# A change to a kernel

A Trainium2 kernel in Tile. Each change is traced through the code before it is run; then its result is given, and at the end why.

## The inputs

From the reference program:

~~~python
D_MODEL = 1024
BATCH = 1
SEQ = 1024
DEPTH = 1
MEM_LEN = 256
HEAD_DIM = 64
NSA_HEADS = 8
NSA_GROUPS = 2
NSA_HPG = NSA_HEADS // NSA_GROUPS
NSA_WIDTH = NSA_HEADS * HEAD_DIM
KV_WIDTH = NSA_GROUPS * HEAD_DIM
CMP_BLOCK = 32
CMP_STRIDE = 16
CMP_HIDDEN = 256
SLC_BLOCK = 64
SLC_TOPK = 16
WINDOW = 512
NSA_Q_BLOCK = 64
FORCE = 1e6
CONV_WIDTH = 512
CONV_KSIZE = 31
MEM_HEADS = 4
MEM_HEAD_DIM = 128
MEM_WIDTH = MEM_HEADS * MEM_HEAD_DIM
N_BRANCH = 3
D_FF = -(-8 * D_MODEL // (3 * 256)) * 256
IN_COLS = NSA_WIDTH + 6 * KV_WIDTH + 3 * NSA_HEADS + 2 * CONV_WIDTH + MEM_WIDTH + N_BRANCH * D_MODEL
RMS_EPS = 1e-6
LN_EPS = 1e-5
kernel_name = "nsa_conformer_memxattn_gated_hybrid"
_drawn_inputs = setup_inputs
def setup_inputs(seed: int = 0) -> dict:
    key = jax.random.key(seed)
    k = jax.random.split(key, 24)
    f32 = jnp.float32
    L = DEPTH
    def nrm(kk, shape, fan_in):
        return jax.random.normal(kk, shape, f32) * (fan_in ** -0.5)
    def gain(kk, shape):
        return 1.0 + 0.02 * jax.random.normal(kk, shape, f32)
    def small(kk, shape):
        return 0.01 * jax.random.normal(kk, shape, f32)
    return {
        "x": jax.random.normal(k[0], (BATCH, SEQ, D_MODEL), f32),
        "mem": jax.random.normal(k[1], (BATCH, MEM_LEN, D_MODEL), f32),
        "norm_mix": gain(k[2], (L, D_MODEL)),
        "w_in": nrm(k[3], (L, D_MODEL, IN_COLS), D_MODEL),
        "nsa_qk_norm": gain(k[4], (L, 4, HEAD_DIM)),
        "cmp_pos": 2.0 * small(k[5], (L, 2, CMP_BLOCK, HEAD_DIM)),
        "cmp_w1": nrm(k[6], (L, 2, CMP_BLOCK * HEAD_DIM, CMP_HIDDEN), CMP_BLOCK * HEAD_DIM),
        "cmp_w2": nrm(k[7], (L, 2, CMP_HIDDEN, HEAD_DIM), CMP_HIDDEN),
        "w_nsa_out": nrm(k[8], (L, NSA_WIDTH, D_MODEL), NSA_WIDTH),
        "conv_w": nrm(k[9], (L, CONV_KSIZE, 1, CONV_WIDTH), CONV_KSIZE),
        "conv_b": small(k[10], (L, CONV_WIDTH)),
        "conv_ln_g": gain(k[11], (L, CONV_WIDTH)),
        "conv_ln_b": small(k[12], (L, CONV_WIDTH)),
        "w_conv_out": nrm(k[13], (L, CONV_WIDTH, D_MODEL), CONV_WIDTH),
        "norm_mem": gain(k[14], (L, D_MODEL)),
        "w_mem_kv": nrm(k[15], (L, D_MODEL, 2 * MEM_WIDTH), D_MODEL),
        "mem_qk_norm": gain(k[16], (L, 2, MEM_HEAD_DIM)),
        "w_mem_out": nrm(k[17], (L, MEM_WIDTH, D_MODEL), MEM_WIDTH),
        "w_out": nrm(k[18], (L, D_MODEL, D_MODEL), D_MODEL),
        "norm_ffn": gain(k[19], (L, D_MODEL)),
        "w_gate": nrm(k[20], (L, D_MODEL, D_FF), D_MODEL),
        "w_up": nrm(k[21], (L, D_MODEL, D_FF), D_MODEL),
        "w_down": nrm(k[22], (L, D_FF, D_MODEL), D_FF),
    }
def setup_inputs(seed=0):
    import zlib
    import numpy as np
    out = dict(_drawn_inputs(seed))
    spreads = {}
    factors = {'norm_mix': 6.408,
     'nsa_qk_norm': 8.0,
     'cmp_pos': 31.723,
     'conv_b': 39.999,
     'conv_ln_g': 32.906,
     'conv_ln_b': 182.206,
     'norm_mem': 8.0,
     'mem_qk_norm': 8.0,
     'norm_ffn': 14.336}
    for name, (base, spread) in spreads.items():
        noise = np.random.default_rng([zlib.crc32(name.encode()), seed]).standard_normal(out[name].shape)
        drawn = base * np.exp(spread * noise) if base else spread * noise
        out[name] = __import__('jax').numpy.asarray(drawn.astype(out[name].dtype))
    for name, factor in factors.items():
        out[name] = (out[name] * factor).astype(out[name].dtype)
    return out
~~~

## The kernel

This version passes the check below. Parts that the changes do not touch are left out, as marked.

~~~python
from contextlib import ExitStack
import concourse.bass as bass
import concourse.tile as tile
from concourse import mybir
from concourse.masks import make_identity
from concourse._compat import with_exitstack
F32 = mybir.dt.float32
F32R = mybir.dt.float32r
BF16 = mybir.dt.bfloat16
AF = mybir.ActivationFunctionType
OP = mybir.AluOpType
AX = mybir.AxisListType
PSUM = bass.MemoryType.PSUM
DRAM = bass.MemoryType.DRAM
P = 128
S = 1024
D = 1024
NT = S // P
KT = D // P
FF = 2816
MEM = 256
NEG = -1.0e30
BIG = 3.0e38
RMS_EPS = 1e-6
LN_EPS = 1e-5
C_Q, C_KC, C_VC, C_KV, C_G, C_A, C_AG, C_QM, C_GM = 0, 512, 640, 768, 1280, 1304, 1816, 2328, 2840
TAPS = 31
FILL, TAP = 2000000, 1000000
ORDER = mybir.DependencyInfo(mybir.DependencyClass.NoSync, mybir.DependencyReason.DATA)
N_EARLY = 12
WB, LAG, SPREAD = 6, 4, 97
TAP_LEAD = 12
N_MAIN, N_W, N_F = 16, 3, 2
@with_exitstack
def hybrid_layer_kernel(
    ctx: ExitStack, tc, x, mem, norm_mix, w_in, nsa_qk_norm, cmp_pos, cmp_w1, cmp_w2, w_nsa_out,
    conv_w, conv_b, conv_ln_g, conv_ln_b, w_conv_out, norm_mem, w_mem_kv, mem_qk_norm, w_mem_out,
    w_out, norm_ffn, w_gate, w_up, w_down, out,
):
    nc = tc.nc
    x, mem, out = x[0], mem[0], out[0]
    w_in, w_mem_kv, w_out = w_in[0], w_mem_kv[0], w_out[0]
    w_gate, w_up, w_down = w_gate[0], w_up[0], w_down[0]
    cp = ctx.enter_context(tc.tile_pool(name="consts", bufs=1))
    slabs = ctx.enter_context(tc.tile_pool(name="slabs", bufs=N_MAIN))
    wsp = ctx.enter_context(tc.tile_pool(name="wsp", bufs=N_W))
    wfp = ctx.enter_context(tc.tile_pool(name="wfp", bufs=N_F))
    stage = ctx.enter_context(tc.tile_pool(name="stage", bufs=2))
    t4p = ctx.enter_context(tc.tile_pool(name="t4p", bufs=4))
    t2p = ctx.enter_context(tc.tile_pool(name="t2p", bufs=6))
    fstp = ctx.enter_context(tc.tile_pool(name="fstp", bufs=1))
    fzp = ctx.enter_context(tc.tile_pool(name="fzp", bufs=2))
    smp = ctx.enter_context(tc.tile_pool(name="smp", bufs=12))
    cnt = [3, 3, 1]
    psp = [ctx.enter_context(tc.tile_pool(name=f"psp{i}", bufs=c, space=PSUM)) for i, c in enumerate(cnt)]
    pfp = ctx.enter_context(tc.tile_pool(name="pfp", bufs=8 - sum(cnt), space=PSUM))
    drp = ctx.enter_context(tc.tile_pool(name="drp", bufs=1, space=DRAM))
    count = [0]
    def nm(s):
        count[0] += 1
        return f"{s}_{count[0]}"
    def slab(shape, dt=F32R):
        return slabs.tile([P] + shape, dt, tag="slab", name=nm("slab"))
    def wslab(shape, dt=F32R):
        return wsp.tile([P] + shape, dt, tag="wsl", name=nm("wsl"))
    def fslab(shape, dt=F32R):
        return wfp.tile([P] + shape, dt, tag="fsl", name=nm("fsl"))
    turn = [0, 0, 0]
    def anyslab(shape, dt=F32R):
        turn[0] += 1
        return (fslab if turn[0] % 5 in (2, 4) else wslab)(shape, dt)
    def t4(shape, dt=F32):
        return t4p.tile([P] + shape, dt, tag="t4", name=nm("t4"))
    def t2(shape, dt=F32, p=P):
        return t2p.tile([p] + shape, dt, tag="t2", name=nm("t2"))
    def small(n):
        if n > 8:
            return smp.tile([P, n], F32, tag="smw", name=nm("smw"), bufs=3)
        return smp.tile([P, n], F32, tag="sm", name=nm("sm"))
    order = [i for j in range(max(cnt)) for i, c in enumerate(cnt) if j < c]
    def bank(shape, dt=F32, p=P, at=None):
        if at is None:
            turn[1] += 1
            at = order[turn[1] % len(order)]
        return psp[at].tile([p] + shape, dt, tag=f"ps{at}", name=nm("ps"))
    def fbank(shape, dt=F32, p=P):
        return pfp.tile([p] + shape, dt, tag="pf", name=nm("pf"))
    def anybank(shape, dt=F32, p=P):
        turn[2] += 1
        j = turn[2] % 8
        return fbank(shape, dt, p) if j == 7 else bank(shape, dt, p, order[j])
    def const(shape, dt, name, p=P):
        return cp.tile([p] + shape, dt, tag=name, name=name)
    class low:
        def __init__(self, by):
            self.by = by
        def __enter__(self):
            self.was = tc.cur_priority
            tc.cur_priority = self.was + self.by
        def __exit__(self, *a):
            tc.cur_priority = self.was
    def sub(eng, o, a, b):
        eng.tensor_tensor(o, a, b, op=OP.subtract)
    def split(hi, lo, src, eng=None):
        m = nc.scalar.copy(hi, src)
        return m, (eng or nc.vector).tensor_tensor(lo, src, hi.bitcast(F32), op=OP.subtract)
    roots = []
    def recip_rms(ss, n, eps, w):
        r = small(w)
        roots.append(nc.scalar.activation(r, ss, AF.Sqrt, scale=1.0 / n, bias=eps).ins)
        q = small(w)
        nc.vector.reciprocal(q, r)
        return q
    products = []
    def mm(o, a, b, start, stop):
        m = nc.tensor.matmul(o, a, b, start=start, stop=stop)
        n = 1
        for d in o.shape[1:]:
            n *= d
        products.append((m.ins, n if a.dtype == F32R else 4 * n))
        return m
    def mm3(o, ah, al, bh, bl, start, stop):
        first = mm(o, ah, bh, start, False)
        mm(o, ah, bl, False, False)
        mm(o, al, bh, False, stop)
        return first
    warm = small(1)
    nc.vector.memset(warm, 1.0)
    nc.scalar.activation(warm, warm, AF.Sqrt)
# ... lines 130 to 140 left out
    nc.gpsimd.affine_select(strip[:, 640:], strip[:, 640:], pattern=[[-1, P]], base=0, channel_multiplier=1,
                            compare_op=OP.is_ge, fill=NEG)
    cmask = const([NT, 64], BF16, "cmask")
    nc.gpsimd.memset(cmask, 0.0)
    nc.gpsimd.affine_select(cmask, cmask, pattern=[[P, NT], [-16, 64]], base=-31, channel_multiplier=1,
                            compare_op=OP.is_ge, fill=NEG)
    rowok = const([1], F32, "rowok")
    nc.gpsimd.memset(rowok, 1.0)
    nc.gpsimd.affine_select(rowok, rowok, pattern=[[0, 1]], base=-31, channel_multiplier=1,
                            compare_op=OP.is_ge, fill=0.0)
# ... lines 151 to 159 left out
    vcmp = const([2, P], F32R, "vcmp")
    zd = drp.tile([3, KT, P, S], F32, tag="zd", name="zd")
    ud = drp.tile([4, P, S], F32, tag="ud", name="ud")
    od = drp.tile([4, P, S], F32, tag="od", name="od")
    md = drp.tile([4, P, S], F32, tag="md", name="md")
    qraw = drp.tile([2, NT, P, 512], F32, tag="qraw", name="qraw")
    gcol = const([2 * KT], F32, "gcol")
    def follow(m, i, why):
        tc.add_manual_dep(m.ins, i.name, ORDER, reason=why)
    his = []
    def norm_row(v, after=None):
        ss = small(1)
        m = nc.scalar.activation(t2([D], BF16), v, AF.Square, accum_out=ss)
        if after is not None:
            follow(m, after, "squares between casts")
        r = recip_rms(ss, D, RMS_EPS, 1)
        nc.vector.tensor_scalar(v, v, r, None, op0=OP.mult)
    def turn_pair(src, g0, dests, after=None):
        for kp in range(4):
            b = turned_pair([src[:, tt, :] for tt in range(2)], kp, after)
            hi, lo = dests(kp)
            for kk in range(2):
                g = gcol[:, g0 + 2 * kp + kk:g0 + 2 * kp + kk + 1]
                his.append(nc.scalar.activation(hi[:, kk], b[:, kk], AF.Copy, scale=g).ins)
                nc.vector.scalar_tensor_tensor(lo[:, kk], b[:, kk], g, hi[:, kk].bitcast(F32), op0=OP.mult,
                                               op1=OP.subtract)
    def turned_pair(js, kp, after=None):
        b = bank([2, 256])
        for kk in range(2):
            k = 2 * kp + kk
            for tt in range(2):
                m = nc.tensor.transpose(b[:, kk, tt * P:(tt + 1) * P], js[tt][:, k * P:(k + 1) * P], ident)
                if after is not None:
                    follow(m, after, "tiles by turns with products")
        return b
    XN = [[None] * 4 for _ in range(2)]
    def xn(hl, k, half, a=0, b=512):
        return XN[half][k // 2][:, hl, k % 2, a:b]
    def rows2(src, r0):
        xs = slab([2, D], F32)
        for tt in range(2):
            nc.sync.dma_start(xs[:, tt, :], src[r0 + tt * P:r0 + (tt + 1) * P, :])
        return xs
    def rows_x(tp):
        for tt in range(2):
            norm_row(xin[tp][:, tt, :], his[-1] if tp else None)
    def turn_x(tp):
        half, q = tp // 2, tp % 2
        if q == 0:
            for kp in range(4):
                XN[half][kp] = slab([2, 2, 512])
        turn_pair(xin[tp], 0, lambda kp: tuple(XN[half][kp][:, hl, :, q * 256:(q + 1) * 256] for hl in range(2)),
                  products[-1][0] if tp else None)
    def unit(src, shape, alloc=wslab, eng=None, load=False):
        if alloc is fslab:
            st = fstp.tile([P] + shape, F32, tag="fst", name=nm("fst"))
        else:
            st = stage.tile([P] + shape, F32, tag="st", name=nm("st"))
        ld = nc.sync.dma_start(st, src)
        w = alloc([2] + shape)
        split(w[:, 0], w[:, 1], st, eng)
        return (w, ld.ins) if load else w
    def col_unit(w, c0, n=P, alloc=wslab, eng=None, load=False):
        return unit(w[:, c0:c0 + n].rearrange("(k p) c -> p k c", p=P), [w.shape[0] // P, n], alloc, eng,
                    load)
    def row_units(w, c0, alloc=wslab, eng=None):
        return [unit(w[u * 512:(u + 1) * 512, c0:c0 + 256].rearrange("(k p) c -> p k c", p=P), [4, 256], alloc, eng)
                for u in range(2)]
    def chan_proj(w, half, act=xn, n=P, alloc=bank):
        o = alloc([512])
        for k in range(KT):
            mm3(o[:n], w[:, 0, k, :], w[:, 1, k, :], act(0, k, half), act(1, k, half), k == 0, k == KT - 1)
        return o
    def tok_proj(ws, tp, act=xn, alloc=bank, between=None):
        o = alloc([2, 256])
        for tt in range(2):
            if tt == 1 and between is not None:
                between()
            t = 2 * tp + tt
            half, a = t // 4, (t % 4) * P
            for k in range(KT):
                w = ws[k // 4]
                mm3(o[:, tt, :], act(0, k, half, a, a + P), act(1, k, half, a, a + P), w[:, 0, k % 4, :],
                    w[:, 1, k % 4, :], k == 0, k == KT - 1)
        return o
    def wide_unit(w, c0, u, alloc=wslab):
        st = stage.tile([P, 2, 512], F32, tag="st", name=nm("st"))
        nc.sync.dma_start(st, wide_rows(w, c0, u))
        if alloc is t4:
            w_ = (t4([2, 512], F32R), t4([2, 512], F32R))
        else:
            w_ = alloc([2, 2, 512])
            w_ = (w_[:, 0], w_[:, 1])
        split(w_[0], w_[1], st)
        return w_
    def wide_rows(w, c0, u):
        return w[u * 256:(u + 1) * 256, c0:c0 + 512].rearrange("(k p) c -> p k c", p=P)
# ... lines 257 to 270 left out
    def queries(ws, t, j, stat):
        h = stat.shape[2]
        ps = wide_proj(ws, t)
        raw, sq = t2([512]), t2([h, 512 // h])
        m = nc.scalar.copy(raw, ps)
        if j == 0:
            follow(m, roots[-1], "behind the next rows' roots")
        nc.sync.dma_start(qraw[j, t], raw)
        nc.scalar.activation(sq, ps.rearrange("p (h d) -> p h d", h=h), AF.Square)
        nc.vector.tensor_reduce(stat[:, t, :], sq, axis=AX.X, op=OP.add)
    def stat_rms(stat):
        nc.scalar.activation(stat, stat, AF.Sqrt, scale=stat.shape[2] / 512.0, bias=RMS_EPS)
        nc.vector.reciprocal(stat, stat)
    def heads_norm(v, qn):
        a, h, d = v.shape[1:]
        sq = t2([a, h, d])
        nc.scalar.activation(sq, v, AF.Square)
        ss = small(a * h)
        nc.vector.tensor_reduce(ss, sq.rearrange("p a h d -> p (a h) d"), axis=AX.X, op=OP.add)
        r = recip_rms(ss, d, RMS_EPS, a * h)
        rb = r.rearrange("p (a h) -> p a h", a=a)[:, :, :, None].to_broadcast([P, a, h, d])
        nc.vector.tensor_tensor(qn, v, rb, op=OP.mult)
    def gain_mul(t, g):
        a, h, d = t.shape[1:]
        nc.vector.tensor_tensor(t, t, g[:, None, None, :].to_broadcast([P, a, h, d]), op=OP.mult)
# ... lines 296 to 344 left out
    def tap(ct, s):
        u, acc = U[ct][:, 0], U[ct][:, 1]
        if s == 0:
            return nc.vector.tensor_scalar(acc, u, cw[:, ct, 30:31], cw[:, ct, 31:32], op0=OP.mult, op1=OP.add)
        return nc.vector.scalar_tensor_tensor(acc[:, s:], u[:, :S - s], cw[:, ct, 30 - s:31 - s], acc[:, s:],
                                              op0=OP.mult, op1=OP.add)
# ... lines 351 to 363 left out
    st = stage.tile([P, KT, 24], F32, tag="st", name=nm("st"))
# ... lines 365 to 382 left out
    def compress_in(kind, c0):
# ... lines 384 to 393 left out
        AB = slab([2, 8, 2, 64], F32)
        A, B = AB[:, 0], AB[:, 1]
# ... lines 396 to 401 left out
    def compress(kind, A, B):
# ... lines 403 to 413 left out
        return hT
    def compress_out(kind, hT, after=None):
        o = bank([64])
        for j in range(2):
# ... lines 418 to 433 left out
        nc.scalar.copy(vcmp[64:], vcmp[:64].bitcast(F32))
    def turn_keys(cat, after):
        b = bank([P], F32R)
        follow(nc.tensor.transpose(b, cat.rearrange("p a d -> p (a d)"), identr), after, "turned behind products")
        nc.vector.tensor_copy(klast[:, :, 0:64], b.rearrange("p (g c) -> p g c", g=2).bitcast(F32))
# ... lines 439 to 446 left out
    MN = [slab([2, 4, 256]) for _ in range(2)]
    turn_pair(xs, KT, lambda kp: tuple(MN[kp // 2][:, hl, 2 * (kp % 2):2 * (kp % 2) + 2, :] for hl in range(2)))
    def mn(hl, k, half, a, b):
        return MN[k // 4][:, hl, k % 4, a:b]
    KM = slab([2, 4, 256])
    VM = slab([2, 2, 512])
    for hp in range(2):
# ... lines 454 to 465 left out
    for hp in range(2):
# ... lines 467 to 469 left out
    def mem_qT(hp, tp):
# ... lines 471 to 480 left out
        QM = t4([2, 2, 256], F32R)
        split(QM[:, 0], QM[:, 1], b)
        return QM
    def mem_softmax(hp, tp, QM):
        pm = t4([2, 2, 256])
        mx, nb, den, rec = small(4), small(4), small(4), small(4)
# ... lines 487 to 495 left out
        for tt in range(2):
            for h in range(2):
                j = 2 * tt + h
                nc.scalar.activation(pm[:, tt, h, :], bs[tt][:, h, :], AF.Exp, scale=msc, bias=nb[:, j:j + 1],
                                     accum_out=den[:, j:j + 1])
        nc.vector.reciprocal(rec, den)
        for tt in range(2):
            for h in range(2):
                j = 2 * tt + h
                nc.gpsimd.tensor_scalar(pm[:, tt, h, :], pm[:, tt, h, :], rec[:, j:j + 1], 1.0,
                                        op0=OP.mult, op1=OP.mult)
        return pm
    def mem_out(hp, tp, pm, after=None):
        pts = []
        for mb in range(2):
            b = bank([2, 256])
            for h in range(2):
                for tt in range(2):
                    m = nc.tensor.transpose(b[:, h, tt * P:(tt + 1) * P], pm[:, tt, h, mb * P:(mb + 1) * P], ident)
                    if after is not None:
                        follow(m, after, "last tiles behind the next products")
            ph, pl = t2([2, 256], F32R), t2([2, 256], F32R)
            split(ph, pl, b)
            pts.append((ph, pl))
        o = bank([2, 256])
        for h in range(2):
            hh = 2 * hp + h
# ... lines 523 to 529 left out
    def mem_attention(hp, ws):
        QM, pm = {0: mem_qT(hp, 0)}, {}
        for tp in range(5):
            if tp < 3:
                QM[tp + 1] = mem_qT(hp, tp + 1)
            if tp < 4:
                pm[tp] = mem_softmax(hp, tp, QM[tp])
                queries(ws, 4 * hp + tp, 1, rqn)
            if 0 < tp < 4 or tp == 4 and hp == 0:
                mem_out(hp, tp - 1, pm[tp - 1])
        return pm[3]
    ws = [wide_unit(w_in, C_Q, u, alloc=slab if u == 3 else wslab) for u in range(4)]
    mem_attention(0, ws)
    pm3 = mem_attention(1, ws)
    stat_rms(rqn)
    KSW = [slab([2, S]) for _ in range(2)]
    nc.vector.tensor_copy(KSW[0][:, :, 0:64], klast[:, :, 0:64].bitcast(F32))
    def key_cols(s, t):
        if s == 1:
            return KSW[1][:, :, t * P:(t + 1) * P]
        return klast if t == NT - 1 else KSW[0][:, :, 64 + t * P:64 + (t + 1) * P]
    VSW = [slab([NT, 2, P]) for _ in range(2)]
    ws = [wide_unit(w_in, C_KV, u, alloc=t4 if u == 3 else wslab) for u in range(4)]
    def keys(t, cat):
        b = bank([2, 2, P], F32R)
        for j in range(4):
            nc.tensor.transpose(b[:, j // 2, j % 2, :], cat[:, j].rearrange("p a d -> p (a d)"), identr)
        for s in range(2):
            nc.vector.tensor_copy(key_cols(s, t), b[:, s].bitcast(F32))
    last = None
    for t in range(NT):
        v = wide_proj(ws, t).rearrange("p (s a g d) -> p s a g d", s=2, a=2, g=2)
        if t == 0:
            mem_out(1, 3, pm3, products[-1][0])
        kn = t2([2, 2, 64])
        heads_norm(v[:, :, 0], kn)
        nc.vector.tensor_tensor(kn, kn, gn[:, 2:4, None, :].to_broadcast([P, 2, 2, 64]), op=OP.mult)
        cat = t2([4, 2, 64], F32R)
        split(cat[:, :, 0, :], cat[:, :, 1, :], kn.rearrange("p s g d -> p (s g) d"))
        for s in range(2):
            split(VSW[s][:, t, :, 0:64], VSW[s][:, t, :, 64:128], v[:, s, 1])
        if last is not None:
            keys(t - 1, last)
        last = cat
    keys(NT - 1, last)
    with low(TAP):
        along = products[first_tap:]
        total, run, j = sum(n for _, n in along), 0, 0
        for m, n in along:
            while j < len(taps) and run * (len(taps) + TAP_LEAD) >= j * total:
                tc.add_manual_dep(tap(*taps[j]).ins, m.name, ORDER, reason="taps along the projections")
                j += 1
            run += n
    for ct in range(4):
        nc.sync.dma_start(ud[ct], U[ct][:, 1])
    def balanced(n):
        return [n] if n <= 4 else [n - n // 2, n // 2]
    def softmax_tail(i, g, br, h0, den, tiles):
        n = len(tiles)
        rec = small(n)
        nc.vector.reciprocal(rec, den)
        if br == 0 and i == 0:
            nc.vector.tensor_scalar(rec, rec, rowok, None, op0=OP.mult)
        for h in range(n):
            c0 = (4 * g + h0 + h) * 3 + br
            nc.gpsimd.tensor_scalar(tiles[h], tiles[h], rec[:, h:h + 1], gsb[:, i, c0:c0 + 1], op0=OP.mult, op1=OP.mult)
    QS, OB, QN, PC, anchors = {}, {}, {}, {}, []
    def load_q(i):
        QN[i] = t2([8, 64])
        nc.sync.dma_start(QN[i].rearrange("p h d -> p (h d)"), qraw[1, i])
        nc.vector.tensor_tensor(QN[i], QN[i], rqn[:, i, :, None].to_broadcast([P, 8, 64]), op=OP.mult)
    def chunks(i, br):
        if br == 2:
            k0, out = max(0, i - 4), []
            for n in balanced(i + 1 - k0):
                out.append((KSW[1], k0 * P, 0, n))
                k0 += n
            return out
        front = i + 1 if i < 3 else (2 if i < 5 else 3)
        out, at = [(KSW[0], 0, 64, front)], front
        while at < min(i + 1, NT - 1):
            n = min(i + 1, NT - 1) - at
            out.append((KSW[0], 64 + at * P, 0, n))
            at += n
        if i == NT - 1:
            out.append((klast, 0, 0, 1))
        return out
    def scores(i, g, br, hp):
        if br == 1 and hp == 0:
            if g == 0 and i + 1 < NT:
                load_q(i + 1)
            qd = t2([4, 2, 64])
            nc.gpsimd.tensor_tensor(qd, QN[i][:, 4 * g:4 * g + 4, None, :].to_broadcast([P, 4, 2, 64]),
                                    gn[:, 0, None, None, :].to_broadcast([P, 4, 2, 64]), op=OP.mult)
            b = bank([4, P], at=1)
            for h in range(4):
                nc.tensor.transpose(b[:, h, :], qd[:, h].rearrange("p a d -> p (a d)"), ident)
            QT = stage.tile([P, 2, 4, P], F32R, tag="st", name=nm("qt"))
            split(QT[:, 0], QT[:, 1], b)
            QS[(i, g)] = QT
            pc = t2([4, 64])
            PC[(i, g)] = [pc[:, h, :] for h in range(4)]
        QT, short = QS[(i, g)], PC[(i, g)]
        nb = i + 1 - (0 if br == 1 else max(0, i - 4))
        turn[0] += 1
        pt = (wslab if turn[0] % 5 < 3 else slab)([2, S], F32)
        tiles = [pt[:, h, :nb * P] for h in range(2)]
        mn_, den = small(8), small(4)
        parts = chunks(i, br)
        for h in range(2):
            hh = 2 * hp + h
            o, last = 0, None
            for ci, (K, c0, lead, n) in enumerate(parts):
                w = lead + n * P
                b = bank([512], at=0)[:, :w]
                mm(b, QT[:, 0, hh, :], K[:, g, c0:c0 + w], True, False)
                mm(b, QT[:, 1, hh, :], K[:, g, c0:c0 + w], False, True)
                if lead:
                    a_ = mn_[:, 6 + h:7 + h]
                    nc.vector.tensor_tensor_reduce(short[hh], b[:, :lead], cmask[:, i, :], op0=OP.add, op1=OP.min,
                                                   scale=-0.125, scalar=BIG, accum_out=a_)
                    nc.scalar.activation(short[hh], short[hh], AF.Exp, scale=-1.0, bias=a_,
                                         accum_out=den[:, 2 + h:3 + h])
                if ci == len(parts) - 1:
                    m = strip[:, 768 - n * P:]
                elif br == 2:
                    m = strip[:, :n * P]
                else:
                    m = strip[:, P:(n + 1) * P]
                acc = mn_[:, 3 * h + ci:3 * h + ci + 1]
                nc.vector.tensor_tensor_reduce(tiles[h][:, o:o + n * P], b[:, lead:], m, op0=OP.add, op1=OP.min,
                                               scale=-0.125, scalar=BIG if last is None else last, accum_out=acc)
                last = acc
                o += n * P
            nc.scalar.activation(tiles[h], tiles[h], AF.Exp, scale=-1.0, bias=last, accum_out=den[:, h:h + 1])
        if br == 1:
            softmax_tail(i, g, 0, 2 * hp, den[:, 2:4], short[2 * hp:2 * hp + 2])
        softmax_tail(i, g, br, 2 * hp, den[:, 0:2], tiles)
        return tiles
    def values(u, tiles):
        i, g, br, hp = u
        if br == 0:
            OB[0] = bank([4, P], at=2)
        o = OB[0]
        if br == 0:
            b = bank([4, P], at=1)
            for h in range(4):
                nc.tensor.transpose(b[:64, h, :], tiles[h], ident)
            pt = t2([4, P], F32R)
            split(pt[:64], pt[64:], b[:64])
            m = mm(o.rearrange("p h q -> p (h q)"), vcmp[:, g, :], pt.rearrange("p h q -> p (h q)"), True, False)
            anchors.append((3, m.ins))
            return
        V = VSW[br - 1]
        k0 = 0 if br == 1 else max(0, i - 4)
        nb = i + 1 - k0
        oh = o[:, 2 * hp:2 * hp + 2, :].rearrange("p h q -> p (h q)")
        for j0 in range(0, nb, 2):
            js = range(j0, min(j0 + 2, nb))
            b = bank([2, 2, P], at=1)
            pt = t4([2, 2, 2 * P], F32R)
            for j in js:
                for h in range(2):
                    nc.tensor.transpose(b[:, j - j0, h, :], tiles[h][:, j * P:(j + 1) * P], ident)
            n = len(js)
            bv = b.rearrange("p j h q -> p j (h q)")
            split(pt[:, 0, :n], pt[:, 1, :n], bv[:, :n])
            for j in js:
                for hl in range(2):
                    m = mm(oh, V[:, k0 + j, g, :], pt[:, hl, j - j0, :], False,
                           br == 2 and hp == 1 and j == nb - 1 and hl == 1)
        anchors.append((WB + nb, m.ins))
        if br == 2 and hp == 1:
            bot = t2([2, 2, P], p=64)
            nc.scalar.copy(bot, o[64:128].rearrange("p (a b) q -> p a b q", b=2))
            oT = t2([2, P])
            for par in range(2):
                nc.vector.tensor_tensor(oT[par * 64:(par + 1) * 64],
                                        o[0:64].rearrange("p (a b) q -> p a b q", b=2)[:, :, par, :],
                                        bot[:, :, par, :], op=OP.add)
            nc.sync.dma_start(od[2 * g:2 * g + 2, :, i * P:(i + 1) * P].rearrange("h p t -> p h t"), oT)
    load_q(0)
    ahead = []
    for i in range(NT):
        for g in range(2):
            for br, hp in ((1, 0), (1, 1), (2, 0), (2, 1)):
                if len(ahead) >= LAG:
                    for u_ in ahead.pop(0):
                        values(*u_)
                now = [((i, g, br, hp), scores(i, g, br, hp))]
                if (br, hp) == (1, 0):
                    now.insert(0, ((i, g, 0, 0), PC[(i, g)]))
                ahead.append(now)
    for us_ in ahead:
        for u_ in us_:
            values(*u_)
    late = (3 * KT - N_EARLY) * 2 * KT
    total = sum(w_ for w_, _ in anchors)
    spread, run = [], 0
    for w_, ins in anchors:
        run += w_
        while len(spread) < min(late, late * run * 100 // (total * SPREAD)):
            spread.append(ins)
    with low(FILL):
        for n_ in range(3 * KT):
            b_, d_ = n_ // KT, n_ % KT
            w = col_unit(w_in, C_GM + b_ * D + d_ * P, alloc=fslab,
                         eng=nc.vector if n_ < N_EARLY else nc.gpsimd)
            for h_ in range(2):
                ps = fbank([512])
                for k in range(KT):
                    first = mm3(ps, w[:, 0, k, :], w[:, 1, k, :], xn(0, k, h_), xn(1, k, h_), k == 0, k == KT - 1)
                    j = ((n_ - N_EARLY) * 2 + h_) * KT + k
                    if j >= 0:
                        tc.add_manual_dep(first.ins, spread[j].name, ORDER, reason="spread over the attention")
                z = fzp.tile([P, 512], F32, tag="fz", name=nm("fz"))
                nc.scalar.copy(z, ps)
                nc.sync.dma_start(zd[b_, d_, :, h_ * 512:(h_ + 1) * 512], z)
    def layer_norm(units):
        U = [slab([2, S], F32) for _ in range(4)]
        for ct in range(4):
            nc.sync.dma_start(U[ct][:, 1], ud[ct])
        def sum4(part):
            for a, b_ in ((0, 1), (2, 3), (0, 2)):
                i0 = U[a][:, part] if (a, b_) != (0, 2) else U[0][:, 0]
                i1 = U[b_][:, part] if (a, b_) != (0, 2) else U[2][:, 0]
                nc.vector.tensor_tensor(U[a][:, 0], i0, i1, op=OP.add)
                yield
        halves = [slice(half * 512, (half + 1) * 512) for half in range(2)]
        yield from sum4(1)
        for c in halves:
            pm_ = anybank([512])
            mm(pm_, ones, U[0][:, 0, c], True, True)
            for ct in range(4):
                nc.vector.tensor_tensor(U[ct][:, 1, c], U[ct][:, 1, c], pm_, op=OP.subtract)
# ... lines 765 to 769 left out
        for c in halves:
            pv = anybank([512])
            mm(pv, ones, U[0][:, 0, c], True, True)
            rs = t2([512])
            nc.scalar.activation(rs, pv, AF.Sqrt, scale=1.0, bias=LN_EPS)
            nc.vector.reciprocal(rs, rs)
            yield
            for ct in range(4):
                nc.vector.tensor_tensor(U[ct][:, 1, c], U[ct][:, 1, c], rs, op=OP.mult)
                if ct % 2:
                    yield
        for ct in range(4):
            nc.scalar.activation(U[ct][:, 0], U[ct][:, 1], AF.Silu, scale=cw[:, ct, 32:33], bias=cw[:, ct, 33:34])
            w = slab([2, S])
            split(w[:, 0], w[:, 1], U[ct][:, 0])
            units.append(w)
            yield
    acc = [slab([2, S], F32) for _ in range(4)]
    MG = [[None] * 4 for _ in range(2)]
    branches = ((2, w_mem_out), (0, w_nsa_out), (1, w_conv_out))
    nxt, conv = [unit(md[k], [S], alloc=slab) for k in range(4)], []
    steps = layer_norm(conv)
    for n_, (br, wt) in enumerate(branches):
        ins = nxt
        for dp in range(4):
            w = unit(wt[0, :, dp * 256:(dp + 1) * 256].rearrange("(k p) c -> p k c", p=P), [4, 256], alloc=anyslab)
            if dp == 2 and n_ == 0:
                nxt = [unit(od[k], [S], alloc=slab) for k in range(4)]
            elif n_ == 1:
                nxt = conv
            for d_ in (2 * dp, 2 * dp + 1):
                for _ in range(n_ + 1):
                    next(steps, None)
                wc = (d_ % 2) * P
                zz = t4([S])
                nc.sync.dma_start(zz, zd[br, d_])
                nc.scalar.activation(zz, zz, AF.Sigmoid)
                for half in range(2):
# ... lines 808 to 820 left out
                    if n_ == 2:
# ... lines 822 to 824 left out
                        split(m[:, 0, d_ % 2, :], m[:, 1, d_ % 2, :], a)
    def mg(hl, k, half, a, b):
        return MG[half][k // 2][:, hl, k % 2, a:b]
    hd = drp.tile([4, P, 2, D], F32, tag="hd", name="hd")
    FH = FF // P // 2
    ad = drp.tile([FF // P, P, S], F32, tag="ad", name="ad")
    ads = drp.tile([4, FH, P, 512], F32, tag="ads", name="ads")
    def emit_act(f, half, a):
        nc.sync.dma_start(ad[f][:, half * 512:(half + 1) * 512], a)
    def left_low(f, a0, a1):
        s_ = t2([512])
        sub(nc.gpsimd, s_, a0, a1)
        nc.sync.dma_start(ads[2, f], s_)
    def left_high(f, a0, a1):
        k = f - FH
        s_ = slab([4, 512], F32)
        nc.sync.dma_start(s_[:, 0], ad[k][:, 512:])
        nc.sync.dma_start(s_[:, 1], ad[k][:, :512])
        nc.gpsimd.tensor_tensor(s_[:, 0], a1, s_[:, 0], op=OP.add)
        sub(nc.gpsimd, s_[:, 1], s_[:, 0], s_[:, 1])
        sub(nc.gpsimd, s_[:, 2], a0, s_[:, 1])
        nc.sync.dma_start(ads[0, k], s_[:, 0])
        nc.sync.dma_start(ads[1, k], s_[:, 1])
        nc.sync.dma_start(ads[3, k], s_[:, 2])
    def gate_up(f):
        return [col_unit(w, f * P, alloc=anyslab) for w in (w_gate, w_up)]
    def plain(f, half, w):
        pg = chan_proj(w[0], half, alloc=anybank)
        s_ = t2([512])
        nc.scalar.activation(s_, pg, AF.Silu)
        pu = chan_proj(w[1], half, alloc=anybank)
        nc.vector.tensor_tensor(s_, pu, s_, op=OP.mult)
        emit_act(f, half, s_)
        return s_
    T = [[None] * 2 for _ in range(4)]
    raw, held, last = [None, None], [[], []], []
    def sb_fz():
        return fzp.tile([P, 2, 256], F32, tag="fz", name=nm("fz"))
    js = [[None] * 2 for _ in range(4)]
    def scale_h(t):
        ss = small(1)
        nc.vector.tensor_tensor(ss, sq2[t][:, 0:1], sq2[t][:, 1:2], op=OP.add)
        r = recip_rms(ss, D, RMS_EPS, 1)
        js[t // 2][t % 2] = t4([D])
        nc.vector.scalar_tensor_tensor(js[t // 2][t % 2], H[t // 2][:, t % 2, :], r, gff, op0=OP.mult, op1=OP.mult)
    def norm_h(tp):
# ... lines 871 to 875 left out
        at = []
        def turned(kp):
            b = turned_pair(js[tp], kp)
            at.append(split(XN[half][kp][:, 0, :, c], XN[half][kp][:, 1, :, c], b))
            return b
        def keep(n, j, v, c=c):
            if T[n][j] is None:
                T[n][j] = slab([2, 2, 512])
            two = split(T[n][j][:, 0, :, c], T[n][j][:, 1, :, c], v)
            if last:
                for pair_ in last:
                    for m, behind in zip(two, pair_):
                        tc.add_manual_dep(m.ins, behind.ins.name, ORDER, reason="sums' parts behind the rows'")
# ... lines 889 to 915 left out
    H = [None] * 4
    gff = fstp.tile([P, D], F32, tag="fst", name="gff")
    nc.sync.dma_start(gff, norm_ffn.to_broadcast([P, D]))
    sq2 = [small(2) for _ in range(NT)]
    def out_units(c):
        return [unit(w_out[u * 256:(u + 1) * 256, c * 512:(c + 1) * 512].rearrange("(k p) c -> p k c", p=P), [2, 512],
                     alloc=anyslab) for u in range(4)]
    nxt = out_units(0)
    for c in range(2):
# ... lines 925 to 928 left out
        for t in range(NT):
            tp, tt = t // 2, t % 2
            half, a = t // 4, (t % 4) * P
            if c == 0 and tt == 0:
                H[tp] = slab([2, D], F32)
            xr = t2([512])
            nc.sync.dma_start(xr, x[t * P:(t + 1) * P, cs])
# ... lines 936 to 940 left out
            h = H[tp][:, tt, cs]
            nc.vector.tensor_tensor(h, ps, xr, op=OP.add)
            nc.scalar.activation(xr, h, AF.Square, accum_out=sq2[t][:, c:c + 1])
            if c == 1:
                if t == NT - 1:
                    w0.append(col_unit(w_up, 0, alloc=anyslab, eng=nc.gpsimd))
                scale_h(t)
                if tt == 1:
# ... lines 949 to 956 left out
    def pieces(f):
        st = []
        for w in (w_gate, w_up):
            r = stage.tile([P, 2, 4, P], F32, tag="st", name=nm("st"))
            nc.sync.dma_start(r, w[:, f * P:(f + 1) * P].rearrange("(u k p) c -> p u k c", p=P, u=2))
            st.append(r)
        g, u = st
        s12, s34 = t4([2, 4, P]), t4([2, 4, P])
        gp = nc.gpsimd
        gp.tensor_tensor(s12[:, 0], u[:, 0], u[:, 1], op=OP.add)
        sub(gp, s12[:, 1], s12[:, 0], g[:, 0])
        sub(gp, s34[:, 0], g[:, 0], u[:, 0])
        sub(gp, s34[:, 1], g[:, 1], s12[:, 1])
        if f % 2 == 0:
            A, S12, S34 = (wslab([2, 2, 4, P]) for _ in range(3))
            U = fstp.tile([P, 2, 4, P], F32R, tag="fst", name=nm("u2"))
            U = (U[:, 0], U[:, 1])
        else:
            A, S12, S34 = (al([2, 2, 4, P]) for al in (fslab, fslab, slab))
            U = tuple(fzp.tile([P, 4, P], F32R, tag="fz", name=nm("u2")) for _ in range(2))
        split(A[:, 0], A[:, 1], g)
        split(S12[:, 0], S12[:, 1], s12)
        split(U[0], U[1], u[:, 1])
        split(S34[:, 0], S34[:, 1], s34)
        return A, S12, S34, U
    def product(w, o):
        ps = anybank([512])
        for k in range(4):
            mm3(ps, w(0, k), w(1, k), o(0, k), o(1, k), k == 0, k == 3)
        return ps
    def seven(f, A, S12, S34, U):
        def wt(t, n_):
            return lambda hl, k: t[:, hl, n_, k, :]
        def xb(half, u):
            return lambda hl, k: xn(hl, 4 * u + k, half)
        def ts(n_):
            return lambda hl, k: T[n_][k // 2][:, hl, k % 2, :]
        def plus(o, a_, b_):
            nc.vector.tensor_tensor(o, a_, b_, op=OP.add)
        p1, c11, u4, c22, c21 = (t2([512]) for _ in range(5))
        nc.scalar.copy(p1, product(wt(A, 0), xb(0, 0)))
        plus(c11, product(wt(A, 1), xb(0, 1)), p1)
        nc.scalar.activation(c11, c11, AF.Silu)
        plus(p1, product(wt(S12, 1), ts(1)), p1)
        p5 = product(wt(S12, 0), ts(0))
        plus(u4, p5, p1)
        plus(u4, product(wt(S34, 1), xb(1, 1)), u4)
        nc.scalar.activation(u4, u4, AF.Silu)
        plus(p1, product(wt(S34, 0), ts(2)), p1)
        plus(c22, p5, p1)
        nc.gpsimd.tensor_tensor(u4, u4, c22, op=OP.mult)
        emit_act(f, 1, u4)
        plus(c21, product(lambda hl, k: U[hl][:, k, :], ts(3)), p1)
        nc.gpsimd.tensor_tensor(c11, c11, c21, op=OP.mult)
        emit_act(f, 0, c11)
        (left_low if f < FH else left_high)(f, c11, u4)
    w = pieces(1)
    for f in range(1, FF // P):
        nxt = pieces(f + 1) if f + 1 < FF // P else None
        seven(f, *w)
        w = nxt
    cols = [slice(0, 512), slice(512, 1024)]
    chain = [slab([2, 2, 512], F32) for _ in range((FH + 1) // 2)]
    pools = ([0, 0, 0, 2], [1, 1, 1, None])
    X, Y = [[fbank([512]) if i is None else bank([512], at=i) for i in at] for at in pools]
    H = [slab([2, D], F32) for _ in range(4)]
    def ch(k):
        return chain[k // 2][:, k % 2]
    def src2():
        turn[0] += 1
        if turn[0] % 3:
            return t4([2, 512])
        return stage.tile([P, 2, 512], F32, tag="st", name=nm("st"))
    def wq(k, kh, dh):
        f = kh * FH + k
        return w_down[f * P:(f + 1) * P, cols[dh]]
    def aq(k, th, kh):
        return ad[kh * FH + k][:, cols[th]]
    def pair(dst, left, right):
        nc.sync.dma_start(dst[:, 0], left)
        nc.sync.dma_start(dst[:, 1], right)
        return dst
    def one(src):
        r = t2([512])
        nc.sync.dma_start(r, src)
        return r
    def p1(k):
        if k in (3, 5, 7, 9):
            tp = (k - 3) // 2
            nc.sync.dma_start(H[tp], hd[tp])
        return pair(src2(), aq(k, 0, 0), wq(k, 0, 0))
    def p5(k):
        c = pair(ch(k), ads[0, k], wq(k, 0, 1))
        sub(nc.vector, c[:, 1], c[:, 1], one(wq(k, 0, 0)))
        return c
    def p6(k):
        c = ch(k)
        nc.sync.dma_start(c[:, 0], ads[1, k])
        sub(nc.vector, c[:, 1], one(wq(k, 1, 1)), c[:, 1])
        return c
    def p3(k):
        return pair(src2(), ads[3, k], wq(k, 1, 1))
    def p7(k):
        c = pair(src2(), ads[2, k], wq(k, 1, 1))
        sub(nc.vector, c[:, 1], c[:, 1], one(wq(k, 0, 1)))
        return c
    def p2(k):
        return pair(src2(), aq(k, 0, 1), wq(k, 1, 0))
    def p4(k):
        c = pair(src2(), aq(k, 1, 1), wq(k, 1, 0))
        sub(nc.vector, c[:, 1], c[:, 1], ch(k)[:, 1])
        return c
    def product(B, srcs, start, last=False):
        def operand(k):
            s_ = srcs(k)
            o = anyslab([2, 2, 512])
            split(o[:, 0], o[:, 1], s_)
            return o
        def run(k, t, o):
            r = slice(t * P, (t + 1) * P)
            ah, al, bh, bl = o[:, 0, 0, r], o[:, 1, 0, r], o[:, 0, 1], o[:, 1, 1]
            for j, (a_, b_) in enumerate(((ah, bh), (ah, bl), (al, bh))):
                nc.tensor.matmul(B[t], a_, b_, start=start and k == 0 and j == 0, stop=k == FH - 1 and j == 2,
                                 skip_group_check=True)
        n_last = 4 if last else 0
        for k in range(FH - n_last):
            o = operand(k)
            for t in range(4):
                run(k, t, o)
        if last:
            rest = [(k, operand(k)) for k in range(FH - n_last, FH)]
            for t in range(4):
                for k, o in rest:
                    run(k, t, o)
    def into(B, th, dh, final):
        for t in range(4):
            tp = 2 * (t // 2) + th
            h = H[tp][:, t % 2, cols[dh]]
            nc.vector.tensor_tensor(h, B[t], h, op=OP.add)
            if final:
                r0 = tp * 256 + t % 2 * P
                nc.sync.dma_start(out[r0:r0 + P, cols[dh]], h)
    product(X, p1, True)
    into(X, 0, 0, False)
    product(Y, p5, True)
    into(Y, 1, 1, False)
    product(X, p6, False)
    into(X, 0, 1, False)
    product(Y, p3, False)
    into(Y, 0, 1, True)
    product(X, p7, False)
    into(X, 1, 1, True)
    product(Y, p2, True)
    into(Y, 0, 0, True)
    product(X, p4, False, True)
    into(X, 1, 0, True)
_INS = ["x", "mem", "norm_mix", "w_in", "nsa_qk_norm", "cmp_pos", "cmp_w1", "cmp_w2", "w_nsa_out", "conv_w", "conv_b",
        "conv_ln_g", "conv_ln_b", "w_conv_out", "norm_mem", "w_mem_kv", "mem_qk_norm", "w_mem_out", "w_out",
        "norm_ffn", "w_gate", "w_up", "w_down"]
_OUTS = [((1, 1024, 1024), "float32")]
def kernel(**inputs):
# ... lines 1118 to 1124 left out
    for name in _INS:
        a = _np.ascontiguousarray(inputs[name])
        arrays[f"in_{name}_dram"] = a
        args.append(nc.dram_tensor(f"in_{name}_dram", a.shape, _mybir.dt.from_np(a.dtype), kind="ExternalInput").ap())
    for i, (shape, dtype) in enumerate(_OUTS):
        dt = _mybir.dt.from_np(_np.dtype(dtype))
        args.append(nc.dram_tensor(f"out_{i}_dram", shape, dt, kind="ExternalOutput").ap())
# ... lines 1132 to 1136 left out
~~~

## The check

Each version is built for the chip and then run in the instruction-level simulator with its race detector on. The run must end, and the outputs must be finite and agree with the reference within bounds. A version can fail by a data race, a semaphore race, a deadlock, NaN or inf, wrong values, a read of memory that it has not written, or a refusal by the build. The simulator fills memory that was never written with NaN and refuses most reads of bytes that still belong to an earlier tile. Tile gives a tile its slot at its first write; tiles of one tag take their slots in the order in which the code first writes them, while other ready work may be reordered; a deadlock over slots is found when the kernel is built.

## Change 1, to the kernel above

~~~diff
--- before.py
+++ after.py
@@ -28,7 +28,7 @@
 FILL, TAP = 2000000, 1000000
 ORDER = mybir.DependencyInfo(mybir.DependencyClass.NoSync, mybir.DependencyReason.DATA)
 N_EARLY = 12
-WB, LAG, SPREAD = 6, 4, 97
+WB, LAG, SPREAD = 6, 6, 97
 TAP_LEAD = 12
 N_MAIN, N_W, N_F = 16, 3, 2
 @with_exitstack
@@ -51,7 +51,7 @@
     fstp = ctx.enter_context(tc.tile_pool(name="fstp", bufs=1))
     fzp = ctx.enter_context(tc.tile_pool(name="fzp", bufs=2))
     smp = ctx.enter_context(tc.tile_pool(name="smp", bufs=12))
-    cnt = [3, 3, 1]
+    cnt = [3, 2, 2]
     psp = [ctx.enter_context(tc.tile_pool(name=f"psp{i}", bufs=c, space=PSUM)) for i, c in enumerate(cnt)]
     pfp = ctx.enter_context(tc.tile_pool(name="pfp", bufs=8 - sum(cnt), space=PSUM))
     drp = ctx.enter_context(tc.tile_pool(name="drp", bufs=1, space=DRAM))
@@ -584,16 +584,12 @@
         nc.sync.dma_start(ud[ct], U[ct][:, 1])
     def balanced(n):
         return [n] if n <= 4 else [n - n // 2, n // 2]
-    def softmax_tail(i, g, br, h0, den, tiles):
-        n = len(tiles)
-        rec = small(n)
-        nc.vector.reciprocal(rec, den)
-        if br == 0 and i == 0:
-            nc.vector.tensor_scalar(rec, rec, rowok, None, op0=OP.mult)
-        for h in range(n):
+    def softmax_tail(i, g, br, h0, rec, tiles):
+        for h in range(2):
             c0 = (4 * g + h0 + h) * 3 + br
             nc.gpsimd.tensor_scalar(tiles[h], tiles[h], rec[:, h:h + 1], gsb[:, i, c0:c0 + 1], op0=OP.mult, op1=OP.mult)
-    QS, OB, QN, PC, anchors = {}, {}, {}, {}, []
+    QS, OB, QN, PC, WT, anchors, peaks, late_turns = {}, {}, {}, {}, {}, [], [], []
+    wd = drp.tile([2 * NT, 20, 32, 4, P], F32, tag="wd", name="wd")
     def load_q(i):
         QN[i] = t2([8, 64])
         nc.sync.dma_start(QN[i].rearrange("p h d -> p (h d)"), qraw[1, i])
@@ -615,7 +611,7 @@
             out.append((klast, 0, 0, 1))
         return out
     def scores(i, g, br, hp):
-        if br == 1 and hp == 0:
+        if br == 2 and hp == 0:
             if g == 0 and i + 1 < NT:
                 load_q(i + 1)
             qd = t2([4, 2, 64])
@@ -627,14 +623,19 @@
             QT = stage.tile([P, 2, 4, P], F32R, tag="st", name=nm("qt"))
             split(QT[:, 0], QT[:, 1], b)
             QS[(i, g)] = QT
+        if br == 1 and hp == 0:
             pc = t2([4, 64])
             PC[(i, g)] = [pc[:, h, :] for h in range(4)]
-        QT, short = QS[(i, g)], PC[(i, g)]
+        QT = QS[(i, g)]
         nb = i + 1 - (0 if br == 1 else max(0, i - 4))
-        turn[0] += 1
-        pt = (wslab if turn[0] % 5 < 3 else slab)([2, S], F32)
-        tiles = [pt[:, h, :nb * P] for h in range(2)]
-        mn_, den = small(8), small(4)
+        if br == 1:
+            short = PC[(i, g)]
+            pt = slab([2, S], F32)
+            tiles = [pt[:, h, :nb * P] for h in range(2)]
+        else:
+            pt = wslab([2 * S], F32)
+            tiles = [pt[:, h * nb * P:(h + 1) * nb * P] for h in range(2)]
+        mn_, den, rec = small(8), small(4), small(4)
         parts = chunks(i, br)
         for h in range(2):
             hh = 2 * hp + h
@@ -657,32 +658,77 @@
                 else:
                     m = strip[:, P:(n + 1) * P]
                 acc = mn_[:, 3 * h + ci:3 * h + ci + 1]
-                nc.vector.tensor_tensor_reduce(tiles[h][:, o:o + n * P], b[:, lead:], m, op0=OP.add, op1=OP.min,
-                                               scale=-0.125, scalar=BIG if last is None else last, accum_out=acc)
+                peaks.append(nc.vector.tensor_tensor_reduce(
+                    tiles[h][:, o:o + n * P], b[:, lead:], m, op0=OP.add, op1=OP.min, scale=-0.125,
+                    scalar=BIG if last is None else last, accum_out=acc).ins)
+                for turned in late_turns:
+                    pass
+                late_turns.clear()
                 last = acc
                 o += n * P
             nc.scalar.activation(tiles[h], tiles[h], AF.Exp, scale=-1.0, bias=last, accum_out=den[:, h:h + 1])
+        n = 4 if br == 1 else 2
+        nc.vector.reciprocal(rec[:, :n], den[:, :n])
         if br == 1:
-            softmax_tail(i, g, 0, 2 * hp, den[:, 2:4], short[2 * hp:2 * hp + 2])
-        softmax_tail(i, g, br, 2 * hp, den[:, 0:2], tiles)
+            if i == 0:
+                nc.vector.tensor_scalar(rec[:, 2:4], rec[:, 2:4], rowok, None, op0=OP.mult)
+            softmax_tail(i, g, 0, 2 * hp, rec[:, 2:4], short[2 * hp:2 * hp + 2])
+        softmax_tail(i, g, br, 2 * hp, rec[:, 0:2], tiles)
+        if br == 2:
+            turn_window(i, g, hp, nb, pt, tiles)
         return tiles
+    def turn_window(i, g, hp, nb, pt, tiles):
+        full = min(nb, 4)
+        if hp == 0:
+            WT[(i, g)] = [(wslab([16, 4, 32], F32)[:, :4 * full], 0, full)]
+            if nb > 4:
+                t5 = pt[:, 2 * nb * P:2 * nb * P + 512].rearrange("p (n h q) -> p n h q", h=4, q=32)
+                WT[(i, g)].append((t5, 4, 1))
+        both = pt[:, :2 * nb * P].rearrange("p (h n k) -> p n h k", h=2, k=32)
+        for T_, j0, n in WT[(i, g)]:
+            late_turns.append(nc.vector.transpose(T_[:, :, 2 * hp:2 * hp + 2, :], both[:, 4 * j0:4 * (j0 + n)]))
+        if hp == 1:
+            for T_, j0, n in WT[(i, g)]:
+                for a in range(4):
+                    nc.sync.dma_start(
+                        wd[2 * i + g, 4 * j0:4 * (j0 + n), :, a, :].rearrange("n k q -> k n q"),
+                        T_[32 * a:32 * a + 32].rearrange("p n h q -> p n (h q)"))
+    def window_values(i, g, part):
+        k0 = max(0, i - 4)
+        nb = i + 1 - k0
+        if part == 0:
+            OB[(i, g)] = bank([4, P], at=2)
+        o = OB[(i, g)].rearrange("p h (a q) -> p h a q", a=4)
+        pairs = list(range(0, nb, 2))
+        cut = (len(pairs) + 1) // 2
+        for j0 in (pairs[:cut] if part == 0 else pairs[cut:]):
+            n = min(2, nb - j0)
+            lo, hi = t4([2, 4, 4, 32], F32R), t4([2, 4, 4, 32], F32R)
+            nc.sync.dma_start(lo[:, :n].bitcast(F32).rearrange("p j a h q -> p j (a h q)"),
+                              wd[2 * i + g, 4 * j0:4 * (j0 + n)].rearrange("(j b) k a q -> (b k) j (a q)", b=4))
+            split(hi[:, :n], lo[:, :n], lo[:, :n].bitcast(F32))
+            for j in range(n):
+                for hl, t_ in enumerate((hi, lo)):
+                    m = mm(o, VSW[1][:, k0 + j0 + j, g, :], t_[:, j].rearrange("p a h q -> p h a q"),
+                           j0 == 0 and j == 0 and hl == 0, False)
+        if part == 0 or len(pairs) > 1:
+            anchors.append((WB + nb, m.ins))
     def values(u, tiles):
         i, g, br, hp = u
-        if br == 0:
-            OB[0] = bank([4, P], at=2)
-        o = OB[0]
+        if br == 2:
+            window_values(i, g, hp)
+            return
+        o = OB[(i, g)]
         if br == 0:
             b = bank([4, P], at=1)
             for h in range(4):
                 nc.tensor.transpose(b[:64, h, :], tiles[h], ident)
             pt = t2([4, P], F32R)
             split(pt[:64], pt[64:], b[:64])
-            m = mm(o.rearrange("p h q -> p (h q)"), vcmp[:, g, :], pt.rearrange("p h q -> p (h q)"), True, False)
+            m = mm(o.rearrange("p h q -> p (h q)"), vcmp[:, g, :], pt.rearrange("p h q -> p (h q)"), False, False)
             anchors.append((3, m.ins))
             return
-        V = VSW[br - 1]
-        k0 = 0 if br == 1 else max(0, i - 4)
-        nb = i + 1 - k0
+        nb = i + 1
         oh = o[:, 2 * hp:2 * hp + 2, :].rearrange("p h q -> p (h q)")
         for j0 in range(0, nb, 2):
             js = range(j0, min(j0 + 2, nb))
@@ -696,10 +742,10 @@
             split(pt[:, 0, :n], pt[:, 1, :n], bv[:, :n])
             for j in js:
                 for hl in range(2):
-                    m = mm(oh, V[:, k0 + j, g, :], pt[:, hl, j - j0, :], False,
-                           br == 2 and hp == 1 and j == nb - 1 and hl == 1)
+                    m = mm(oh, VSW[0][:, j, g, :], pt[:, hl, j - j0, :], False,
+                           hp == 1 and j == nb - 1 and hl == 1)
         anchors.append((WB + nb, m.ins))
-        if br == 2 and hp == 1:
+        if hp == 1:
             bot = t2([2, 2, P], p=64)
             nc.scalar.copy(bot, o[64:128].rearrange("p (a b) q -> p a b q", b=2))
             oT = t2([2, P])
@@ -712,7 +758,7 @@
     ahead = []
     for i in range(NT):
         for g in range(2):
-            for br, hp in ((1, 0), (1, 1), (2, 0), (2, 1)):
+            for br, hp in ((2, 0), (2, 1), (1, 0), (1, 1)):
                 if len(ahead) >= LAG:
                     for u_ in ahead.pop(0):
                         values(*u_)
~~~

### Trace

1. Hunks in order.
 - `LAG` goes from 4 to 6.
 - `cnt = [3, 2, 2]`: PSUM pools psp0, psp1 and psp2, tags `ps0`, `ps1`, `ps2`. The sum stays 7, so `pfp` keeps one bank.
 - `softmax_tail` takes a ready `rec`. New lists `peaks` and `late_turns`, dict `WT`, DRAM tile `wd` [16, 20, 32, 4, 128] F32.
 - `scores`: the query transpose moves to br 2, hp 0. Window tiles sit flat in a `wslab`, selected tiles in a `slab`. One reciprocal covers both `den` parts.
 - `turn_window`: DVE 32x32 transposes to `T_`, then DMAs to `wd`.
 - `window_values`: DMAs from `wd`, a split, matmuls into `OB[(i, g)]`.
 - `values`: br 0 and br 1 accumulate on the window's bank, and `stop` moves to br 1, hp 1.
 - Unit order becomes (2,0), (2,1), (1,0), (1,1).

2. `cnt` first, since every `bank` call depends on it. `order = [i for j in range(max(cnt)) for i, c in enumerate(cnt) if j < c]` gives j=0: 0,1,2; j=1: 0,1,2; j=2: 0. That is seven entries, so `order[j]` in `anybank` for j = 0..6 stays in range. PSUM total is 3+2+2+1 = 8 banks, which the chip has. The rotating users need only short-lived banks.

3. Users that hold banks explicitly: `scores` uses `at=0` and `at=1`; `values` uses `at=1`, and `at=2` for OB. The printed tail of the kernel has another: `pools = ([0, 0, 0, 2], [1, 1, 1, None])` with `X, Y = [[fbank([512]) if i is None else bank([512], at=i) for i in at] for at in pools]`. No hunk touches that line. X asks for three `ps0` tiles and one `ps2`: 3 of 3 and 1 of 2 fit. Y asks for three `ps1` tiles and one `pf`. `ps1` now has bufs=2. Question: do the three `ps1` tiles have to be live together?

4. Y's lifetimes. First writes come in `product(Y, p5, True)`: per k, `for t in range(4): run(k, t, o)`. Y[0], Y[1], Y[2] are first written at k=0, t=0, 1, 2. Each is then written at k=1..10, read in `into(Y, 1, 1, False)`, written again in `product(Y, p3, False)` and `product(Y, p2, True)`, and last read in `into(Y, 0, 0, True)`. The same tile objects serve all three products, so no slot of Y[0] or Y[1] is released before that last `into`.
 With two slots, Y[0] and Y[1] take both. Y[2]'s k=0 matmul needs a third and waits for the release of one of them.

5. Could reordering save it by running Y[0] to its end first? Each p5 operand is `anyslab([2, 2, 512])`, from `wsl` (3 slots) or `fsl` (2 slots), so at most five operands exist at once. Operand k is read by `run(k, 2, o)` for Y[2], so operand 0 cannot be released until Y[2] has a slot. FH = 2816 // 128 // 2 = 11, so Y[0] needs operands 0..10 before its first `into`. At most five can be had while Y[2] is blocked. Y[0] therefore never finishes, Y[2] never starts, and operand 0 is never freed. The cycle holds for every schedule. Before the change `ps1` had three slots and the three tiles fit exactly.

6. Whether the tracing stage refuses something earlier. `wd`: 16*20*32*4*128*4 bytes is about 21 MB of DRAM, not SBUF. `pt` for the window: nb is at most 5, so 2*5*128 = 1280 plus 512 = 1792 elements of 2048. `both` rearranges [P, 2*nb*P] as h, n = 4*nb, k = 32, a consistent split. For i = 7, nb = 5, full = 4: the main T_ holds 16 blocks, t5 holds n = 4, h = 4, q = 32, 512 elements. Input slice `both[:, 16:20]` has 4 blocks, and the output is `[:, :, 2*hp:2*hp+2, :]`, [P, 4, 2, 32]. The shapes agree. The Trainium skill's VectorE page describes this transpose as independent 32x32 blocks, SBUF to SBUF, which is how it is used.

7. Values through `wd`: T_[32a+k, n, h, q] holds the weight of query 32a+q, key 32n+k, head h. The DMA puts partition group a at `wd[.., n, k, a, (h q)]`. The read `"(j b) k a q -> (b k) j (a q)"` has b stride 32*4*128 = 16384 = 32 times k's stride 512, so (b k) merges, and partition b*32+k is the key within tile j. The matmul reads `t_[:, j].rearrange("p a h q -> p h a q")` into `o` as p h a q: query index a*32+q. The layout is right. `lo` is read into hi and then overwritten in place by the subtraction, elementwise on equal addresses.

8. First read of `wd` against its writers: `window_values(i, g, 0)` pops six steps after the (2,0) scores, so hp 1's transposes and the eight-or-fewer DMAs (at step +1) are already traced, and Tile orders them as a dependency on the `wd` tile. For i = 0, pairs = [0], cut = 1: part 1 has an empty list, and `if part == 0 or len(pairs) > 1` keeps `m` from being read unbound.

9. PSUM flags: the window's first matmul, j0 = 0, j = 0, hl = 0, has start and covers all 512 columns; br 0 and br 1 follow without it into that same bank. Pop order is (2,0), (2,1), then br 0 with (1,0), then (1,1), so start is issued first on TensorE, which completes matmuls in order. `OB` gets two slots, and its last reader is under br 1, hp 1. This closes.

10. Slots in the attention. `pc` of unit m is allocated at step 4m+2 and read by `values` at 4m+8. In between come about six further `t2` allocations: br 0's `pt`, QN, `qd`, `bot`, `oT`, and the next `pc`. From a free pool the short-lived ones are back before the next `pc`, so only the two `pc` tiles and at most two QN tiles are held. Tight, yet not shown to block. `wsl` takes two `pt` tiles and one T_ per (i, g), three slots, and all are drained by the transposes and the `wd` DMAs without waiting for `values`.

11. The loop `for turned in late_turns: pass` records no edge; with `late_turns.clear()` it has no effect on results. `rowok` still scales only `rec[:, 2:4]` at i = 0, as br 0 did before.

12. Weighing: the attention rewrite holds up in layout, flags and first writes. The certain fault is the untouched `[1, 1, 1, None]` asking for three long-lived `ps1` tiles from a pool cut to two. It is met on every schedule, and slot deadlocks are found when the kernel is built, before anything runs. A tracing refusal would come earlier, but none was found. Forecast: the build reports a deadlock over the `ps1` slots in the last products.

Verdict before the run: it deadlocks (chance of passing: 3 in 100).

### Result

The version deadlocked.

~~~text
DeadlockException: Deadlock detected!
Tile st_2334_13690 (needed by I-13691, InstDMACopy from kernel.py::1082) is waiting for a slot of tag 'st' of pool 'stage' (bufs=2); all of that tag's slots are held by st_2322_13582, st_2328_13636.
Tile t4_2332_13672 (needed by I-13673, InstDMACopy from kernel.py::1082) is waiting for a slot of tag 't4' of pool 't4p' (bufs=4); all of that tag's slots are held by t4_2320_13564, t4_2324_13600, t4_2326_13618, t4_2330_13654.
Tile ps_2248_12915 (needed by I-13141, InstMatmult from kernel.py::1125) is waiting for a slot of tag 'ps1' of pool 'psp1' (bufs=2); all of that tag's slots are held by ps_2246_12913, ps_2247_12914.
Tile wsl_2287_13232 (needed by I-13233, InstTensorCopy from kernel.py::105) is waiting for a slot of tag 'wsl' of pool 'wsp' (bufs=3); all of that tag's slots are held by wsl_2277_13132, wsl_2279_13152, wsl_2283_13192.
Tile fsl_2291_13272 (needed by I-13273, InstTensorCopy from kernel.py::105) is waiting for a slot of tag 'fsl' of pool 'wfp' (bufs=2); all of that tag's slots are held by fsl_2281_13172, fsl_2285_13212.
Tile t2_2343_13773 (needed by I-13774, InstDMACopy from kernel.py::1087) is waiting for a slot of tag 't2' of pool 't2p' (bufs=6); all of that tag's slots are held by t2_2308_13447, t2_2310_13466, t2_2312_13485, t2_2314_13504, t2_2316_13523, t2_2318_13542.
If the tiles on a line above must be live at the same time, raise bufs= for their tag or give some of them another tag.
  line 1178, in kernel: with _tile.TileContext(nc, schedule_with_timeline_sim=True) as tc:
~~~

## Trying a fix

Steps 3 to 5 found it: `ps_2248_12915` waits for tag `ps1`, bufs=2, held by `ps_2246_12913` and `ps_2247_12914`. The `wsl`, `fsl`, `st`, `t4` and `t2` waits queue behind it. Y's third bank must come from `ps2`, whose second slot X leaves free.

~~~diff
--- before.py
+++ after.py
@@ -1064,5 +1064,5 @@
     cols = [slice(0, 512), slice(512, 1024)]
     chain = [slab([2, 2, 512], F32) for _ in range((FH + 1) // 2)]
-    pools = ([0, 0, 0, 2], [1, 1, 1, None])
+    pools = ([0, 0, 0, 2], [1, 1, 2, None])
     X, Y = [[fbank([512]) if i is None else bank([512], at=i) for i in at] for at in pools]
     H = [slab([2, D], F32) for _ in range(4)]
~~~

X and Y now take three `ps0`, two `ps1`, two `ps2` and one `pf` tile, exactly the eight slots of the four pools. X[3] is first written before Y[2], so the two `ps2` tiles need no release from each other. No arithmetic changes. The remaining risk is a fault in the rewritten attention that the build deadlock hid: the 32x32 turns, the trip through `wd`, or the bank shared by three branches. Steps 7 to 9 of the trace hold, so passing is likely. Chance of passing: 85 in 100.

The patched version passed the check.

The run confirms that the one-line patch cures the fault: Y[2] now has a `ps2` slot of its own, and the outputs pass in the simulator, though the patched version was not run on a chip. No order is added, and nothing of the change is given up. The rewritten attention passed in this same run, so the risk that the forecast named did not appear. That X[3] and Y[2] need no release from each other follows from the two slots of `ps2`, not from which of them is first written earlier.

## Why change 1 failed

Tiles of one tag that must be live together need that many slots, however the work is ordered. The rule follows from what the check states about slots: a tile gets one at its first write, and a shortage that no release can end is found when the kernel is built. Before the change, the 3 in the middle of `cnt = [3, 3, 1]` protected the line `pools = ([0, 0, 0, 2], [1, 1, 1, None])`.

On a chip. The build stops while the instructions are being ordered, so no program exists and nothing reaches a chip.

The trace in hindsight. The forecast was right, and steps 3 to 5 decided it: they hold, and the message confirms the pool, the tag and the full operand slots.

Step 10 left the `t2` slots of the attention as tight but not shown to block. The message names no attention tile, and the patched version passes. That version keeps the attention rewrite as the change made it, so its passing run also bears out the layout and accumulation readings of steps 7 to 9 in the simulator. No second fault showed.

To carry over. When a change moves banks between PSUM pools, recount every place that takes banks from them by index, including unedited lines far from the diff, and compare the number of tiles live together with each tag's new bufs.
